# A change to a kernel

A Trainium2 kernel in raw Bass. Each change is traced through the code before it is run; then its result is given, and at the end why.

## The inputs

From the reference program:

~~~python
D_MODEL = 1024
BATCH = 1
SEQ = 1024
DEPTH = 1
DEC_BATCH = 8
DEC_SEQ = 4
PAST_LEN = 256
PAGE_SIZE = 128
N_HEADS_A = D_MODEL // 256
HEAD_DIM_A = 128
WIDTH_A = N_HEADS_A * HEAD_DIM_A
CONV_W = 4
DELTA_CHUNK = 64
WINDOWS = (128, 512, 2048)
DILATIONS = (1, 4, 16)
N_GROUPS = 3
HEADS_PER_GROUP = D_MODEL // 256
HEAD_DIM_B = 64
N_HEADS_B = N_GROUPS * HEADS_PER_GROUP
WIDTH_B = N_HEADS_B * HEAD_DIM_B
WIDTH_B_OUT = HEADS_PER_GROUP * HEAD_DIM_B
Q_BLOCK = 128
D_FF = 4 * D_MODEL
IN_SPLITS = (3 * WIDTH_A, WIDTH_A, N_HEADS_A, N_HEADS_A, WIDTH_B, WIDTH_B, WIDTH_B, D_MODEL, D_MODEL)
N_IN = 3 * WIDTH_A + WIDTH_A + 2 * N_HEADS_A + 3 * WIDTH_B + 2 * D_MODEL
EPS = 1e-6
kernel_name = 'dilated_delta_hybrid_step'
_drawn_inputs = setup_inputs
def setup_inputs(seed: int = 0) -> dict:
    key = jax.random.key(seed)
    ks = jax.random.split(key, 20)
    f32 = jnp.float32
    def nrm(k, shape, s=1.0):
        return jax.random.normal(k, shape, f32) * s
    wl = [min(w, PAST_LEN) for w in WINDOWS]
    dt = jnp.exp(jax.random.uniform(ks[11], (DEPTH, N_HEADS_A), f32,
                                    float(np.log(1e-3)), float(np.log(1e-1))))
    return {
        'x_prompt': nrm(ks[0], (BATCH, SEQ, D_MODEL)),
        'x_sample': nrm(ks[1], (DEC_BATCH, DEC_SEQ, D_MODEL)),
        'cache_win0': nrm(ks[2], (DEPTH, DEC_BATCH, wl[0], 2, HEADS_PER_GROUP, HEAD_DIM_B)),
        'cache_win1': nrm(ks[3], (DEPTH, DEC_BATCH, wl[1], 2, HEADS_PER_GROUP, HEAD_DIM_B)),
        'cache_win2': nrm(ks[4], (DEPTH, DEC_BATCH, wl[2], 2, HEADS_PER_GROUP, HEAD_DIM_B)),
        'state_delta': nrm(ks[5], (DEPTH, DEC_BATCH, N_HEADS_A, HEAD_DIM_A, HEAD_DIM_A), 0.3),
        'state_conv': nrm(ks[6], (DEPTH, DEC_BATCH, CONV_W - 1, 3 * WIDTH_A)),
        'norm1': 1.0 + nrm(ks[7], (DEPTH, D_MODEL), 0.02),
        'w_in': nrm(ks[8], (DEPTH, D_MODEL, N_IN), D_MODEL ** -0.5),
        'conv_w': nrm(ks[9], (DEPTH, CONV_W, 3 * WIDTH_A), CONV_W ** -0.5),
        'a_log': jnp.log(jax.random.uniform(ks[10], (DEPTH, N_HEADS_A), f32, 1.0, 16.0)),
        'dt_bias': dt + jnp.log(-jnp.expm1(-dt)),
        'gnorm_a': 1.0 + nrm(ks[12], (DEPTH, HEAD_DIM_A), 0.02),
        'w_br_a': nrm(ks[13], (DEPTH, WIDTH_A, D_MODEL), WIDTH_A ** -0.5),
        'w_br_b': nrm(ks[14], (DEPTH, WIDTH_B_OUT, D_MODEL), WIDTH_B_OUT ** -0.5),
        'w_out': nrm(ks[15], (DEPTH, D_MODEL, D_MODEL), D_MODEL ** -0.5),
        'norm2': 1.0 + nrm(ks[16], (DEPTH, D_MODEL), 0.02),
        'w_up': nrm(ks[17], (DEPTH, D_MODEL, D_FF), D_MODEL ** -0.5),
        'w_down': nrm(ks[18], (DEPTH, D_FF, D_MODEL), D_FF ** -0.5),
        'final_norm': 1.0 + nrm(ks[19], (D_MODEL,), 0.02),
    }
def setup_inputs(seed=0):
    import zlib
    import numpy as np
    out = dict(_drawn_inputs(seed))
    spreads = {}
    factors = {'gnorm_a': 8.0, 'norm2': 3.264, 'final_norm': 2.848}
    for name, (base, spread) in spreads.items():
        noise = np.random.default_rng([zlib.crc32(name.encode()), seed]).standard_normal(out[name].shape)
        drawn = base * np.exp(spread * noise) if base else spread * noise
        out[name] = jnp.asarray(drawn.astype(out[name].dtype))
    for name, factor in factors.items():
        out[name] = (out[name] * factor).astype(out[name].dtype)
    return out
~~~

## The kernel

This version passes the check below. Parts that the changes do not touch are left out, as marked.

~~~python
from contextlib import ExitStack
import numpy as np
import concourse.bass as bass
from concourse import mybir
F32, F32R = mybir.dt.float32, mybir.dt.float32r
ALU, ACT, AX = mybir.AluOpType, mybir.ActivationFunctionType, mybir.AxisListType
P = 128
D, DFF = 1024, 4096
TP, NSEQ, TSEQ = 1024, 8, 4
TS = NSEQ * TSEQ
T = TP + TS
NG, TN = 3, (TP + NSEQ * TSEQ) // 3
KD = D // P
# ... lines 14 to 97 left out
def build(nc, a):
    ctx = ExitStack()
    with ctx:
# ... lines 101 to 118 left out
        WH, WL = sb("WH", [P, 2, KD, P], F32R), sb("WL", [P, 2, KD, P], F32R)
# ... lines 120 to 125 left out
        dense = [ctx.enter_context(nc.psum_tensor(f"dense{t}", [P, 512], F32)) for t in range(NG)]
        work = [ctx.enter_context(nc.psum_tensor(f"work{t}", [P, 512], F32)) for t in range(5)]
        w_in = a["w_in"][0].rearrange("(k p) n -> p k n", p=P)
        tiles9 = [(TN * g + P * k, P if k < 2 else TN - 2 * P) for g in range(NG) for k in range(3)]
        chV, chA, chG = (Chain(sem(n)) for n in ("own_vector", "own_scalar", "own_pool"))
        V, A, G, PE = nc.vector, nc.scalar, nc.gpsimd, nc.tensor
# ... lines 132 to 138 left out
        def split_hi(act, n0, n, loads, k=KD, raw=Wraw):
# ... lines 140 to 142 left out
            if n == 2:
                act.wait_ge(sem("ab_done"), NG)
            A.activation(WH[:, s, 0:k], raw[:, s, 0:k], ACT.Copy).then_inc(sem("w_hi"), 1)
        def split_lo(pool, n0, n, k=KD, raw=Wraw):
            s = n0 % 2
            pool.wait_ge(sem("w_hi"), n + 1)
            G.tensor_tensor(WL[:, s, 0:k], raw[:, s, 0:k], WH[:, s, 0:k].bitcast(F32),
                            ALU.subtract).then_inc(sem("w_split"), 1)
        def product(n0, t, out, xH, xL, k0=0, nk=KD, before_last=None):
            s = n0 % 2
            cols = slice(TN * t, TN * t + TN)
            for k in range(nk):
                if k == nk - 1 and before_last:
                    before_last()
                for i, (w, x) in enumerate(((WH, xH), (WH, xL), (WL, xH))):
                    ins = PE.matmul(out[:, 0:TN], w[:, s, k0 + k, :], x[:, k, cols],
                                    start=(k == 0 and i == 0), stop=(k == nk - 1 and i == 2))
            return ins
        def job(pe, n0, n, t, xH=None, xL=None, before_last=None):
            if t == 0:
                pe.wait_ge(sem("w_split"), n + 3)
            pe.wait_ge(sem(f"d_free{t}"), n)
# ... lines 165 to 171 stand in the diff
        def again(name):
            return sem(AGAIN[name][0])
        def wait_again(eng, name, n):
            eng.wait_ge(again(name), AGAIN[name][1] + n)
        def apart(eng):
            eng.sem_inc(sem("apart"), 1)
        def part(pe, n0, n, p):
# ... lines 179 to 183 left out
            for i, (w, x) in enumerate(((WH, hH), (WH, hL), (WL, hH))):
# ... lines 185 to 194 left out
        def fill_pair(act, n0, n, it, c, before):
            x, t = c // NG, c % NG
# ... lines 197 to 238 left out
        def start_pool(pool):
# ... lines 240 to 242 left out
            for t in range(NG):
                pool.sem_inc(sem(f"d_free{t}"), 1)
            G.memset(xs[0:1, 0, 0:P], 1.0)
            G.memset(ones[:], 1.0).then_inc(sem("zeroed"), 1)
            G.memset(ab_v[:], 0.0).then_inc(sem("zeroed"), 1)
            G.memset(row_t[:], 0.0).then_inc(sem("zeroed"), 1)
            G.memset(ssk[:], 0.0)
            G.memset(at[:], 0.0).then_inc(sem("zeroed"), 1)
            pool.wait_ge(sem("w_hi"), 1)
            G.tensor_tensor(WH[:, 0, :, TS:2 * TS], Wraw[:, 0, :, 0:TS], WH[:, 0, :, 0:TS].bitcast(F32), ALU.subtract).then_inc(sem("w_split"), 1)
# ... lines 253 to 297 left out
        def start_vector(dve):
# ... lines 299 to 302 left out
            def scaled(m):
                n = tiles9[m][1]
                dve.wait_ge(sem("root"), m + 1)
                chV.link(dve, V.reciprocal(rx[0:n, m:m + 1], rx[0:n, m:m + 1]))
                if m >= 2:
                    dve.wait_ge(sem("turned"), 2 * (m - 1))
                V.scalar_tensor_tensor(out=xs[0:n, m % 2], in0=xt[0:n, m % 6], scalar=rx[0:n, m:m + 1], in1=norm1_b[0:n, :],
                                       op0=ALU.mult, op1=ALU.mult).then_inc(sem("x_scaled"), 1)
            def low(m):
                c, n = tiles9[m]
                for half in range(2):
                    dve.wait_ge(sem("h_hi"), 2 * m + half + 1)
                    k4 = slice(4 * half, 4 * half + 4)
                    V.tensor_tensor(hL[:, k4, c:c + n], tile_of(bank_of(m, half), n), hH[:, k4, c:c + n].bitcast(F32),
                                    ALU.subtract).then_inc(sem("h_lo"), 1)
# ... lines 318 to 321 left out
            scaled(0)
            for m in range(1, 3):
                mean(m)
                scaled(m)
# ... lines 326 to 328 left out
            scaled(3)
            mean(4)
            for m in range(3, 9):
                if m < 8:
                    scaled(m + 1)
# ... lines 334 to 336 left out
        def start_tensor(pe):
# ... lines 338 to 356 left out
            for t in range(NG):
                pe.wait_ge(sem("h_lo"), 6 * t + 6)
                cols = slice(TN * t, TN * t + TN)
                for n, out in ((N_AB, work[4]), (N_HEAD, dense[t])):
# ... lines 361 to 365 left out
                    terms = ((WH, hH), (WH, hL), (WL, hH)) if n else ((WH, hH), (WH, hL))
                    for k in range(KD):
                        for i, (w, x) in enumerate(terms):
# ... lines 369 to 425 left out
        S_OUT = slice(TS, 2 * TS)
# ... lines 427 to 438 left out
        def ab_pool(pool):
            split_lo(pool, N_HEAD + 1, N_HEAD + 1)
            pool.wait_ge(sem("h_lo"), 18)
            G.memset(osum[:], 0.0).then_inc(sem("zeroed"), 1)
# ... lines 443 to 479 left out
        def ab_rows(dve):
# ... lines 481 to 484 left out
            for lo, n, w in ((0, NCH, P), (TP, NSEQ, TSEQ)):
                x = row_t[0:8, lo:lo + n * w].rearrange("p (c i) -> p c i", i=w)
                y = row_t[64:72, lo:lo + n * w].rearrange("p (c i) -> p c i", i=w)
                ins = V.tensor_tensor(y, x[:, :, w - 1:w].to_broadcast([8, n, w]), x, ALU.subtract)
                chV.link(dve, ins)
            V.memset(col[:, NCH], 0.0).then_inc(sem("rows_ready"), 1)
        def ab_cols(dve):
            for i, (lo, hi) in enumerate(((0, 5), (5, 8))):
# ... lines 493 to 498 left out
        def ab_tensor(pe):
# ... lines 500 to 502 left out
            for t, (c, n) in enumerate(tokens):
# ... lines 504 to 508 left out
        def head_sync(sp, h, first=False):
# ... lines 510 to 550 left out
        def head_pool(pool, h):
# ... lines 552 to 562 left out
            for s in range(2):
                G.tensor_tensor(at_lvl[s], at[:, 0:NCH], masks[:, 1 + s:2 + s].to_broadcast([P, NCH, P]), ALU.mult).then_inc(sem("lvl_made"), 1)
            G.memset(t64[:], 0.0).then_inc(sem("lvl_made"), 1)
# ... lines 566 to 568 left out
            G.tensor_tensor(wm, nw[:, TP:T].rearrange("p (o i) -> p o i", o=1).to_broadcast([P, NSEQ, TS]), own_row[:], ALU.mult).then_inc(sem("smp_made"), 1)
            G.tensor_tensor(qm, qg[:, TP:T].rearrange("p (o i) -> p o i", o=1).to_broadcast([P, NSEQ, TS]), own_row[:], ALU.mult).then_inc(sem("smp_made"), 1)
            G.tensor_tensor(kdm, kd[0:TS, NCH:NCH + 1].to_broadcast([TS, NSEQ, P]),
# ... lines 572 to 718 left out
        def head_vector(dve, h):
# ... lines 720 to 830 left out
            V.tensor_tensor(small8[:, 1], at[0:TS, NCH, 0:TS], work[3][0:TS, 0:TS], ALU.subtract).then_inc(sem("s8_read"), 1)
            dve.wait_ge(sem("z_done"), 4 * h + 1)
            V.scalar_tensor_tensor(out=t32[:, :, 0:16], in0=t16[:], scalar=halves[:, 0:1], in1=work[1][:, 0:NCH * 16].rearrange("p (t i) -> p t i", i=16),
                                   op0=ALU.mult, op1=ALU.subtract).then_inc(sem("tt_set"), 1)
# ... lines 835 to 1112 left out
        def filled(act, g, i, n, skip=0, upto=99):
            groups = range(parts_done(g, n - 1) // KD if n else 0, (parts_done(g, n) if n < 15 else 24 * NFILL[g]) // KD)
            for c in groups[skip:upto]:
# ... lines 1116 to 1119 left out
                else:
                    x, t = c // NG, c % NG
                    dst = gb_d[bass.ds(4 * (g - 1) + 2 * i + x, 1)].rearrange("o p t -> (o p) t")
                    fill_out(act, n0 + x, n0 + x + per * i, t, c % 2, before + c // 2, dst)
                if c % NG == NG - 1:
                    j = c // NG + 2
# ... lines 1126 to 1132 left out
        def att_sync(sp, g, i, first=False):
# ... lines 1134 to 1170 left out
        def att_pool(pool, g, i):
            it = 2 * g + i
            if it == 0:
                pool.wait_ge(sem("o_turned"), 3 * NH + 1)
                G.memset(q_smp[:].rearrange("p b c -> p (b c)"), 0.0).then_inc(sem("own_zeroed"), 1)
# ... lines 1176 to 1182 left out
                act.wait_ge(sem("own_zeroed"), 1)
# ... lines 1184 to 1261 left out
        def att_vector(dve, g, i):
# ... lines 1263 to 1280 left out
            def prob_read(n):
                w, k0 = is_wide(g, n) + 1, n % 2 if g == 2 else 0
                dve.wait_ge(sem("pt_done"), NCH * it + (n + 1 if g < 2 else n // 2 * 2 + 2))
                V.tensor_copy(prob_t[:, n % 2, :, 0:w], work[2][:].rearrange("p (e k q) -> p e k q", e=2, k=2)[:, :, k0:k0 + w]).then_inc(sem("pt_read"), 1)
            def lowest(n):
                dve.wait_ge(sem("scores"), NCH * it + n + 1)
# ... lines 1287 to 1291 left out
            for m in range(NPAIR + 1):
# ... lines 1293 to 1301 left out
                if m:
                    dve.wait_ge(sem("pv_done"), NPAIR * it + m)
# ... lines 1304 to 1311 left out
            dve.wait_ge(sem("pt_s"), it + 1)
            V.tensor_copy(pt_smp[:, 0:2 * ncache(g)], work[2][:, 0:2 * ncache(g)])
            V.tensor_copy(prob_st[:], work[3][0:TS, 2 * P:4 * P].rearrange("p (r x) -> p r x", r=2)).then_inc(sem("pt_s_read"), 1)
# ... lines 1315 to 1323 left out
        def att_tensor(pe, g, i):
# ... lines 1325 to 1340 left out
            def prob_turned(n):
# ... lines 1342 to 1346 left out
                ins.then_inc(sem("pt_done"), 1)
            def scored(n):
# ... lines 1349 to 1352 left out
                ins.then_inc(sem("scores"), 1)
            for m in range(NPAIR + 1):
# ... lines 1355 to 1387 left out
                if m:
# ... lines 1389 to 1401 left out
                    ins.then_inc(sem("pv_done"), 1)
# ... lines 1403 to 1422 left out
            ins.then_inc(sem("pt_s"), 1)
            for n in range(12, 14):
                fill_parts(n)
            pe.wait_ge(sem("pt_s_read"), it + 1)
# ... lines 1427 to 1452 left out
        x1 = sb("x1", [P, KD, T], F32, sc_x)
# ... lines 1454 to 1460 left out
        summed = sb("summed", [P, NG, 2, TN], F32, sc_c)
        sc_c.close()
        flat = x1[:].rearrange("p k t -> p (k t)")
# ... lines 1464 to 1477 left out
        KH, TH, QN = KD // 2, T // 2, T // 4
        NU = DFF // (2 * P)
        room = sb("room", [P, 3 * T + NT9 * P - T], F32, sc_u)
        sc_b = ExitStack()
        bH, bL = sb("bH", [P, 3, KH, TH], F32R, sc_b), sb("bL", [P, 3, KH, TH], F32R, sc_b)
# ... lines 1483 to 1485 left out
        u_in = flat.rearrange("p (g k t) -> p g k t", g=NG, k=KD)
        x_odd, t_odd = (parts[:, x].rearrange("p m h t -> p (m h t)") for x in (0, 1))
        uH, uL = hH, hL
        tH, tL = (x[:].rearrange("p k t -> p (k t)").rearrange("p (o k t) -> p o k t", o=4, k=KH) for x in (hH, hL))
# ... lines 1490 to 1492 left out
        T_AT = {"P6": 0, "P4": 1, "P5": 2, "P7": 3}
        B_AT = {"P1": 0, "P2": 1, "P3": 2}
        END_ORDER = ("P1", "P6", "P4", "P5", "P7", "P2", "P3")
        S1, S3, S2, S4 = 1, 2, 3, 4
        BANKS = {"P1": (dense[0], dense[1]), "P2": (dense[0], dense[1]), "P3": (work[3], work[4]), "P4": (work[3], work[4]),
                 "P5": (dense[2], work[0]), "P6": (work[1], work[2]), "P7": (work[1], work[2])}
        W_BLOCK = {"P1": (0, 0), "P2": (0, 1), "P3": (0, 1), "P6": (0, 0), "P4": (1, 1), "P7": (1, 0)}
        def order_of(p):
            return ("P1", "P3", "P2", "P5", "P6", "P4", "P7") if p < NU - 1 else END_ORDER
        def split_of(p):
            return ("P1", "P2", "P3", "P5", "P6", "P4", "P7") if p < NU - 1 else END_ORDER
        def raw_of(p):
            return (Wraw if p % 2 else Wnext)[:].rearrange("p m (k h) d -> p m h k d", h=2)
        def w_operand(p, name):
            if name == "P5":
                return s_first
            m, h = W_BLOCK[name]
            return raw_of(p)[:, m, h]
        def ring(x, p, name):
            s = (7 * p + split_of(p).index(name) + 2) % 4
            return x[:].rearrange("p s k d -> p (s k) d")[:, KH * s:KH * s + KH]
        def x_operand(name):
            return (bH[:, B_AT[name]], bL[:, B_AT[name]]) if name in B_AT else (tH[:, T_AT[name]], tL[:, T_AT[name]])
        def u_part(p, name, c):
            return 14 * p + 2 * order_of(p).index(name) + c + 1
        def quarters(k):
# ... lines 1519 to 1525 stand in the diff
            return x.rearrange("p (h t) -> p h t", h=2)
        xcol = room[:, 0:NT9 * P].rearrange("p (t d) -> p t d", d=P)
        sq_in, sq_sum = room[:, NT9 * P:NT9 * P + T], room[:, NT9 * P + T:NT9 * P + 2 * T]
        rms2 = sq_sum.rearrange("p (g t) -> p g t", g=NG)
        held = sq_in.rearrange("p (x c t) -> p x c t", x=2, c=2)
# ... lines 1531 to 1541 left out
        LAST = [(m, t) for m in range(2) for t in range(NG)] + [(m, t) for t in range(NG) for m in range(2, KD)]
# ... lines 1543 to 1559 left out
        def end_sync(sp):
# ... lines 1561 to 1568 left out
            sp.wait_ge(sem("pv_done"), NPAIR * 6)
# ... lines 1570 to 1581 left out
            def branch_gates(i, j):
                b = 2 * i + j
                sp.wait_ge(sem("summed"), 3 * b + 3)
                for x, src in enumerate((ga_d, gb_d)):
# ... lines 1586 to 1591 left out
            for j in range(2):
                for t in range(NG):
# ... lines 1594 to 1604 left out
            def up_load(p):
                for m in range(2):
                    sp.dma_start((Wraw if p % 2 else Wnext)[:, m], w_up[:, :, (2 * p + m) * P:(2 * p + m + 1) * P]).then_inc(again(f"uw_in{p % 2}"), 16)
            def x1_store(o):
                sp.wait_ge(sem("x1_made"), 3 * o + 9)
                sp.dma_start(x1_d[o], x1[:, o]).then_inc(again("x1_out"), 16)
# ... lines 1611 to 1617 left out
            def x1_load(o, n, name):
                sp.dma_start(x1f[:, o:o + n], x1_d[o:o + n].rearrange("k p t -> p k t")).then_inc(again(name), 16)
            def u_load(q, t):
                for s in range(3):
                    wait_again(sp, f"u_out{s}", 2 * sets_stored(q, s))
                sp.dma_start(u_in[:, t], u_d[q * KD:q * KD + KD].rearrange("k p t -> p k t")[:, :, TN * t:TN * t + TN]).then_inc(again(f"u_in{t}"), 16)
# ... lines 1624 to 1642 left out
            for p in range(NU):
                if p + 2 < NU:
                    wait_again(sp, "uw_lo", 7 * p + 7)
                    up_load(p + 2)
                if p == NU - 2:
                    wait_again(sp, "uw_lo", 7 * p + 7)
                    for m in range(2):
                        down_load(0, m)
                if p == NU - 1:
# ... lines 1652 to 1656 left out
                    wait_again(sp, "uw_lo", 7 * NU)
                    down_load(0, 2)
                    wait_again(sp, "u_part", u_part(p, "P3", 1))
                    x1_load(4, 2, "x1_in4")
                for c in range(2):
                    k = 2 * p + c
                    wait_again(sp, "u_squared", k + 1)
# ... lines 1664 to 1671 stand in the diff
                    u_load(0, p - 6)
            for q in range(0, 4):
                for m in range(8):
                    if q or m >= 3:
                        down_load(q, m)
                    if 2 <= m < 2 + NG and q < 3:
# ... lines 1678 to 1687 left out
                k = min(n, TP - c)
                sp.dma_start(a["y_prompt"][0, c:c + k], y_tile(j)[0:k]).then_inc(sem(y_sems[min(j % 6, 3)][0]), 16)
            sp.wait_ge(sem("cache_out"), 16 * 6 * 4)
            for x, (name, before) in enumerate(y_sems):
                sp.wait_ge(sem(name), before + 16 * (2, 2, 3, 3)[x])
# ... lines 1693 to 1699 stand in the diff
                return t_odd[:, TH * half:TH * half + TH].rearrange("p (k t) -> p k t", k=1)
            return x1_t(name)[:, k]
        def end_pool(pool):
            def up_lo(x):
                p, name = x // 7, split_of(x // 7)[x % 7]
                wait_again(pool, "uw_hi", x + 1)
                G.tensor_tensor(ring(WL, p, name), w_operand(p, name), ring(WH, p, name).bitcast(F32), ALU.subtract).then_inc(again("uw_lo"), 1)
# ... lines 1707 to 1710 left out
            G.memset(ones_all[:], 1.0).then_inc(sem("zeroed"), 1)
            split_lo(pool, N_BR, N_BR, 6)
            split_lo(pool, N_BR + 1, N_BR + 1, 6)
            for i in range(0, KD // 2):
                for j in range(2):
                    n0, b = N_BR + j, 2 * i + j
                    for t in range(NG):
                        pool.wait_ge(sem("h_hi"), 3 * b + t + 19)
                        cols = slice(TN * t, TN * t + TN)
                        G.tensor_tensor(hL[:, bass.ds(b, 1), cols], summed[:, t:t + 1, 0], hH[:, bass.ds(b, 1), cols].bitcast(F32), ALU.subtract).then_inc(sem("h_lo"), 1)
                    split_lo(pool, n0, n0 + 2 + 2 * i)
            for i in range(0, KD // 2):
                for j in range(2):
                    n0, o = N_OUT + j, 2 * i + j
# ... lines 1725 to 1739 stand in the diff
                split_lo(pool, n, n, raw=Wnext if n < N_MLP + 2 else Wraw)
            for m in range(6):
                pool.wait_ge(sem("w_hi"), N_LAST + m + 3)
                G.tensor_tensor(wdL[:, m], Wraw[:, (N_LAST + m) % 2], wdH[:, m].bitcast(F32), ALU.subtract).then_inc(sem("w_split"), 1)
        def end_scalar(act):
# ... lines 1745 to 1779 left out
            def branch(i, last):
                for j in range(2):
# ... lines 1782 to 1784 left out
                    for t in range(NG):
# ... lines 1786 to 1794 left out
            def scaled(o):
                wait_again(act, "x1_out", 16 * o + 16)
                act.wait_ge(sem("h_lo"), 43 + o)
                act.wait_ge(sem("x1_squared"), o + 2)
                A.activation(x1[:, bass.ds(o, 1)], x1[:, bass.ds(o, 1)], ACT.Copy, scale=vec[:, bass.ds(NORM2 + o, 1)]).then_inc(again("g_set"), 1)
            def up_hi(x):
                p, name = x // 7, split_of(x // 7)[x % 7]
                if x < 4:
                    act.wait_ge(sem("d_done"), 3 * (N_MLP + x // 2))
                else:
                    pp, before = (x - 4) // 7, split_of((x - 4) // 7)[(x - 4) % 7]
                    wait_again(act, "u_part", u_part(pp, before, 1))
                if name in ("P1", "P2", "P4"):
                    wait_again(act, f"uw_in{p % 2}", 32 * (p // 2) + 32)
                else:
                    wait_again(act, "w_sums", 4 * p + {"P5": S1, "P7": S3, "P6": S2, "P3": S4}[name])
                A.activation(ring(WH, p, name), w_operand(p, name), ACT.Copy).then_inc(again("uw_hi"), 1)
            def t_hi(name, i):
                k = T_CUTS[name][i]
                A.activation(tH[:, T_AT[name], k], t_source(name, k), ACT.Copy).then_inc(again("t_hi"), 1)
            def part_copy(p, name, c):
                wait_again(act, "u_part", u_part(p, name, c))
                if p:
                    wait_again(act, "part_used", 14 * p - 14 + (5 + 2 * c if name == "P1" else 3 + c))
                A.activation(held[:, name != "P1", c], BANKS[name][c][:, 0:QN], ACT.Copy).then_inc(again("part_read"), 1)
# ... lines 1820 to 1822 left out
            def first_pair():
                A.activation(x_odd, x1[:, KD - 1], ACT.Copy, scale=vec[:, NORM2 + KD - 1:NORM2 + KD]).then_inc(again("g_set"), 1)
                wait_again(act, "t_sum", 4)
                act.wait_ge(sem("d_done"), 3 * N_MLP + 3)
                t_hi("P5", 0)
                copies(0, "P1")
                t_hi("P5", 1)
# ... lines 1830 to 1852 stand in the diff
                    if o < KD - 2:
                        split_hi(act, n0, n0 + 2 + 2 * i, (n0 + 2) // 2 + 5 + i)
                    elif j:
                        up_hi(2)
                    act.wait_ge(sem("x1_made"), 3 * o + 9)
                    act.wait_ge(sem("sq_added"), o + 1)
                    apart(act)
                    x = x1[:, bass.ds(o, 1)]
                    if j:
                        A.activation(bH[:, 1:3, i], halves_of(x1[:, o]), ACT.Copy, scale=vec[:, bass.ds(NORM2 + o, 1)]).then_inc(sem("h_hi"), 1)
                    else:
                        A.activation(bH[:, 0, i], x1[:, o, 0:TH], ACT.Copy, scale=vec[:, bass.ds(NORM2 + o, 1)]).then_inc(sem("h_hi"), 1)
# ... lines 1865 to 1871 left out
            def pair(p):
                def more(*ops):
                    for x in ops:
                        up_hi(7 * p + x)
# ... lines 1876 to 1884 left out
            def end_pair(p):
                copies(p, "P1")
                up_hi(7 * p + 4)
                up_hi(7 * p + 5)
                copies(p, "P4")
                up_hi(7 * p + 6)
            for p in range(NU - 1):
                pair(p)
            end_pair(NU - 1)
            def down_hi(n):
                if n == N_MLP:
                    wait_again(act, "u_part", u_part(NU - 1, "P7", 1))
                elif n == N_MLP + 1:
                    wait_again(act, "u_part", u_part(NU - 1, "P3", 1))
                split_hi(act, n, n, n // 2 + 5, raw=Wnext if n < N_MLP + 2 else Wraw)
            def u_hi(q, t, half):
                act.wait_ge(sem("u_made"), 6 * q + 2 * t + half + 1)
                if q:
                    done(act, N_MLP + 8 * q - 1, t)
                else:
# ... lines 1905 to 1915 stand in the diff
                    if m == 7:
                        for t in range(NG):
                            for half in range(2):
                                u_hi(q + 1, t, half)
# ... lines 1920 to 1947 left out
        def share_args(dve, stat, share, low):
            chV.link(dve, V.tensor_tensor(low, stat[:, :, 0, :, :, HB + 1], stat[:, :, 1, :, :, HB + 1], ALU.min))
            chV.link(dve, V.tensor_tensor(low, low, stat[:, :, 2, :, :, HB + 1], ALU.min))
            for g in range(3):
                ins = V.tensor_tensor(share[:, :, g], low, stat[:, :, g, :, :, HB + 1], ALU.subtract)
# ... lines 1953 to 1964 left out
        def end_vector(dve):
            def oa_low(x):
                dve.wait_ge(sem("oa_hi"), x + 1)
                V.tensor_tensor(oaL[:, 2 * x:2 * x + 2], oa_in[:, 2 * x:2 * x + 2], oaH[:, 2 * x:2 * x + 2].bitcast(F32), ALU.subtract).then_inc(sem("oa_split"), 1)
# ... lines 1969 to 1977 left out
            def ob_low(t):
# ... lines 1979 to 1982 left out
                V.tensor_tensor(ob_cols(obL, t), work[3 + t % 2][:, 0:2 * P].rearrange("p (k t) -> p k t", k=2)[:, :, 0:n],
                                ob_cols(obH, t).bitcast(F32), ALU.subtract).then_inc(sem("ob_split"), 1)
# ... lines 1985 to 2001 left out
            for i in range(0, KD // 2):
                for j in range(2):
                    n0, b = N_BR + j, 2 * i + j
                    dve.wait_ge(sem("gates_set"), b + 1)
                    for t in range(NG):
                        cols = slice(TN * t, TN * t + TN)
# ... lines 2008 to 2018 left out
            def x_sum(out, x, y):
                chV.link(dve, V.tensor_tensor(out, x, y, ALU.subtract))
            def t_first(k):
                wait_again(dve, "g_set", 2 * k + 1)
                return V.tensor_tensor(x1[:, 2 * k, 0:TH], x1[:, 2 * k, TH:T], x1[:, 2 * k, 0:TH], ALU.subtract)
            def t_rest(k):
                wait_again(dve, "g_set", 2 * k + 2)
                x_sum(x1[:, 2 * k, TH:T], x1[:, 2 * k + 1, TH:T], x1[:, 2 * k, TH:T])
                x_sum(x1[:, 2 * k + 1, TH:T], x1[:, 2 * k + 1, TH:T], x1[:, 2 * k, 0:TH])
                return V.tensor_tensor(x1[:, 2 * k + 1, 0:TH], x1[:, 2 * k + 1, TH:T], x1[:, 2 * k + 1, 0:TH], ALU.subtract)
            def w_sum(p, out, x, y, op):
                V.tensor_tensor(out, x, y, op).then_inc(again("w_sums"), 1)
            def w_first(p):
                w = raw_of(p)
                wait_again(dve, f"uw_in{p % 2}", 32 * (p // 2) + 32)
                if p:
                    wait_again(dve, "uw_lo", 7 * (p - 1) + 4)
                w_sum(p, s_first, w[:, 1, 0], w[:, 1, 1], ALU.add)
                wait_again(dve, "w_sums", 4 * p + S1)
                w_sum(p, w[:, 1, 0], w[:, 0, 0], w[:, 1, 0], ALU.subtract)
            def w_second(p):
                w = raw_of(p)
                wait_again(dve, "w_sums", 4 * p + S3)
                wait_again(dve, "uw_lo", 7 * p + 1)
                w_sum(p, w[:, 0, 0], s_first, w[:, 0, 0], ALU.subtract)
            def w_third(p):
                w = raw_of(p)
                wait_again(dve, "w_sums", 4 * p + S2)
                wait_again(dve, "uw_lo", 7 * p + split_of(p).index("P2") + 1)
                w_sum(p, w[:, 0, 1], w[:, 0, 1], w[:, 0, 0], ALU.subtract)
            for i in range(0, KD // 2):
                for j in range(2):
                    n0, o = N_OUT + j, 2 * i + j
                    if j and i:
# ... lines 2053 to 2063 stand in the diff
                        dve.wait_ge(sem("x_cols"), 3 * o + t + 2)
                        x = x1[:, bass.ds(o, 1), c:c + n]
                        V.tensor_tensor(x, x, work[t][:, 0:n].rearrange("p (o t) -> p o t", o=1), ALU.add).then_inc(sem("x1_made"), 1)
                    dve.wait_ge(sem("h_hi"), o + 43)
                    if j:
                        V.scalar_tensor_tensor(out=bL[:, 1:3, i], in0=halves_of(x1[:, o]), scalar=vec[:, bass.ds(NORM2 + o, 1)],
                                               in1=bH[:, 1:3, i].bitcast(F32), op0=ALU.mult, op1=ALU.subtract).then_inc(sem("h_lo"), 1)
                    else:
                        V.scalar_tensor_tensor(out=bL[:, 0, i], in0=x1[:, o, 0:TH], scalar=vec[:, bass.ds(NORM2 + o, 1)],
                                               in1=bH[:, 0, i].bitcast(F32), op0=ALU.mult, op1=ALU.subtract).then_inc(sem("h_lo"), 1)
            def t_lo(nth, name, i):
# ... lines 2075 to 2089 stand in the diff
                ins.then_inc(again("part_used"), 1)
                wait_again(dve, "part_used", 14 * p + nth)
            def pair(p):
                sets = [quarters(2 * p + c) for c in range(2)]
                def bank(name, c):
                    return BANKS[name][c][:, 0:QN]
                def c11(c, x, nth):
                    wait_again(dve, "u_part", u_part(p, "P2", c))
                    used(V.tensor_tensor(x[:, 0, 0], held[:, 0, c], bank("P2", c), ALU.add), p, nth)
                def u3(c, x, nth):
                    wait_again(dve, "u_part", u_part(p, "P7", c))
                    used(V.tensor_tensor(x[:, 1, 0], x[:, 1, 1], bank("P7", c), ALU.add), p, nth)
                    used(V.tensor_tensor(x[:, 1, 1], x[:, 1, 0], bank("P5", c), ALU.add), p, nth + 1)
                def squares():
                    for x in sets:
                        x = x.rearrange("p m h t -> p (m h t)")
                        V.scalar_tensor_tensor(out=x, in0=x, scalar=0.0, in1=x, op0=ALU.max, op1=ALU.mult).then_inc(again("u_squared"), 1)
# ... lines 2107 to 2112 left out
                if p == NU - 1:
                    for c, x in enumerate(sets):
                        set_free(c)
                        wait_again(dve, "u_part", u_part(p, "P6", c))
                        wait_again(dve, "part_read", 4 * p + 1 + c)
                        used(V.tensor_tensor(x[:, 1, 1], held[:, 0, c], bank("P6", c), ALU.add), p, 1 + c)
                    w_third(p)
                    for c, x in enumerate(sets):
                        wait_again(dve, "u_part", u_part(p, "P5", c))
                        used(V.tensor_tensor(x[:, 0, 1], x[:, 1, 1], bank("P5", c), ALU.add), p, 3 + c)
# ... lines 2123 to 2143 stand in the diff
                    set_free(c)
                    wait_again(dve, "part_read", 4 * p + 1 + c)
                    c11(c, x, 1 + c)
                for c, x in enumerate(sets):
                    wait_again(dve, "u_part", u_part(p, "P5", c))
                    wait_again(dve, "part_read", 4 * p + 3 + c)
                    used(V.tensor_tensor(x[:, 0, 1], held[:, 1, c], bank("P5", c), ALU.add), p, 3 + c)
# ... lines 2151 to 2161 stand in the diff
                    chV.link(dve, V.reciprocal(rms2[:, p - 2], rms2[:, p - 2]))
                if p + 1 < NU - 1:
                    w_third(p + 1)
                for c, x in enumerate(sets):
                    u3(c, x, 9 + 3 * c)
                    used(V.tensor_tensor(x[:, 1, 0], x[:, 1, 0], bank("P4", c), ALU.subtract), p, 11 + 3 * c)
                squares()
            def mean_square(t):
                dve.wait_ge(sem("sq_total"), t + 1)
                V.tensor_scalar(rms2[:, t], dense[t % 2][:, 0:TN], 1.0 / D, EPS, ALU.mult, ALU.add).then_inc(again("rms_read"), 1)
                wait_again(dve, "rms_read", t + 1)
            def u_scaled(q, t):
                wait_again(dve, f"u_in{t}", 16 * q + 16)
                for half in range(2):
                    k = slice(KH * half, KH * half + KH)
                    V.tensor_tensor(u_in[:, t, k], u_in[:, t, k], rms2[:, t:t + 1].to_broadcast([P, KH, TN]), ALU.mult).then_inc(sem("u_made"), 1)
            def u_low(q, t, half):
                k = slice(KH * half, KH * half + KH)
                dve.wait_ge(sem("u_hi"), u_at(q, t, half))
                V.tensor_tensor(uL[:, k, TN * t:TN * t + TN], u_in[:, t, k], uH[:, k, TN * t:TN * t + TN].bitcast(F32), ALU.subtract).then_inc(sem("u_lo"), 1)
            for p in range(NU):
                pair(p)
            for q in range(3):
                for m in range(8):
                    if q == 0 and m % 2 == 0 and m < 6:
                        wait_again(dve, ("x1_in", "x1_in2", "x1_in4")[m // 2], 16 if m else 32)
                    for t in range(NG):
# ... lines 2189 to 2191 left out
                        if m == 7:
                            for half in range(2):
                                u_low(q + 1, t, half)
                    if 4 <= m < 4 + NG:
# ... lines 2196 to 2201 left out
            def normed(p):
                j, k0, nk, x, bank = y_part(p)
                n, cols = tiles9[j][1], slice(P * k0, P * k0 + P * nk)
# ... lines 2205 to 2243 left out
        def end_tensor(pe):
# ... lines 2245 to 2259 left out
            for t in range(NG):
# ... lines 2261 to 2264 left out
            for t in range(NG):
                pe.wait_ge(sem("ob_split"), NCH + t // 2)
                product(N_BR, t, work[t], obH, obL, NH, 2).then_inc(sem("d_done"), 1)
            for i in range(0, KD // 2):
                for j in range(2):
# ... lines 2270 to 2273 left out
                    for t in range(NG):
# ... lines 2275 to 2278 left out
            for i in range(0, KD // 2):
                for j in range(2):
                    n0, o = N_OUT + j, 2 * i + j
                    for t in range(NG):
# ... lines 2283 to 2285 left out
                    for t, (c, n) in enumerate(tokens):
# ... lines 2287 to 2289 left out
            def bank_free(p, name, c):
                first = p == NU - 1
                if name == "P2":
                    wait_again(pe, "part_read", 4 * p + 1 + c)
                elif name == ("P3" if first else "P4"):
                    wait_again(pe, "part_read", 4 * p + 3 + c)
                elif name == "P7":
                    wait_again(pe, "part_used", 14 * p + (1 + c if first else 5 + 2 * c))
                elif p:
                    wait_again(pe, "part_used", 14 * p - 14 + (1 + c if name == "P1" else {"P6": 9, "P5": 10, "P3": 11, "P4": 11}[name] + 3 * c))
                    if p == 2 and name == "P1":
                        wait_again(pe, "rms_read", 3)
                elif name == "P1":
                    pe.wait_ge(sem(f"d_free{c}"), N_MLP)
                elif name == "P5":
                    pe.wait_ge(sem("d_free2"), N_MLP)
                    pe.wait_ge(sem("x1_made"), 3 * KD + 6)
            def strassen(p, name, c, k0=0, k1=KH):
                if c == 0 and k0 == 0:
                    wait_again(pe, "uw_lo", 7 * p + split_of(p).index(name) + 1)
                if k0 == 0:
                    bank_free(p, name, c)
                xH, xL = x_operand(name)
                wH, wL = ring(WH, p, name), ring(WL, p, name)
                cols = slice(QN * c, QN * c + QN)
                for k in range(k0, k1):
# ... lines 2316 to 2327 stand in the diff
                if k1 == KH:
                    ins.then_inc(again("u_part"), 1)
            def square_sum(t):
                PE.matmul(dense[t % 2][:, 0:TN], ones_all[:, :], sq_sum[:, TN * t:TN * t + TN], start=True, stop=True).then_inc(sem("sq_total"), 1)
            for p in range(NU):
                for name in order_of(p):
# ... lines 2334 to 2341 left out
                    if p == 1 and name == "P5":
                        pe.wait_ge(sem("sq_added"), KD + 1)
                        wait_again(pe, "part_used", 14 * p + 2)
                        for t in range(2):
                            square_sum(t)
                    if p == 1 and name == "P4":
                        wait_again(pe, "rms_read", 1)
                        square_sum(2)
            for q in range(3):
                for m in range(8):
                    n = N_MLP + m + 8 * q
                    for t in range(NG):
                        if t == 0:
# ... lines 2355 to 2361 stand in the diff
                            for i, (w, x) in enumerate(((WH, uH), (WH, uL), (WL, uH))):
                                ins = PE.matmul(dense[t][:, 0:TN], w[:, n % 2, k], x[:, k, TN * t:TN * t + TN], start=(k == 0 and i == 0), stop=(k == KD - 1 and i == 2))
                        ins.then_inc(sem("d_done"), 1)
            def y_turn(p):
# ... lines 2366 to 2378 left out
            for idx, (m, t) in enumerate(LAST):
# ... lines 2380 to 2383 left out
                wh, wl = (x[:, (N_LAST + m) % 2] for x in (WH, WL)) if m < 2 else (x[:, m - 2] for x in (wdH, wdL))
                out, cols = dense[idx % 3], slice(TN * t, TN * t + TN)
                pe.wait_ge(sem(f"d_free{idx % 3}"), N_LAST + idx // 3)
                for k in range(KD):
# ... lines 2388 to 2390 left out
                    for i, (w, x) in enumerate(((wh, hH), (wh, hL), (wl, hH))):
# ... lines 2392 to 2468 left out
~~~

## The check

Each version is built for the chip and then run in the instruction-level simulator with its race detector on. The run must end, and the outputs must be finite and agree with the reference within bounds. A version can fail by a data race, a semaphore race, a deadlock, NaN or inf, wrong values, a read of memory that it has not written, or a refusal by the build. The simulator fills memory that was never written with NaN and refuses most reads of bytes that still belong to an earlier tile. The race detector takes semaphore waits and drains, with what follows from them, as order. Queue order serves between TensorE's matmuls and transposes, except in the row-tile case below; on another engine it does not order a compute instruction's write after an earlier compute instruction's read, whatever the distance. It also counts as data races, when nothing orders them, two engines on one PSUM bank and 32-partition quadrant, reads included; two matmuls from different row tiles of one tiling mode into one bank and quadrant; and two Pool instructions in which different Q7 cores both read or both write the same 16 partitions, the cores being counted from each operand's start partition. A wait on an engine's compute instruction covers its earlier compute instructions. Most reads of SBUF or PSUM bytes last written under another tensor's name are refused, padding included.

## Change 1, to the kernel above

~~~diff
--- before.py
+++ after.py
@@ -165,7 +165,7 @@
             product(n0, t, dense[t], hH if xH is None else xH, hL if xL is None else xL, before_last=before_last).then_inc(sem("d_done"), 1)
         AGAIN = {"u_part": ("kct_done", 20), "part_read": ("kct_read", 20), "part_used": ("o_read_t", 24), "w_sums": ("pt_read", 48),
                  "uw_hi": ("exps", 96), "uw_lo": ("own_zeroed", 1), "u_squared": ("akv_set", 12), "t_hi": ("aq_set", 12),
-                 "t_lo": ("pt_s_read", 6), "t_lo_pool": ("pv_done", 24), "t_sum": ("pt_done", 48), "g_set": ("scores", 48), "rms_read": ("pt_s", 6),
+                 "t_lo": ("pt_s_read", 6), "t_sum": ("pt_done", 48), "g_set": ("scores", 48), "rms_read": ("pt_s", 6),
                  "uw_in0": ("x_in0", 32), "uw_in1": ("x_in1", 32), "u_out0": ("x_in2", 48), "u_out1": ("x_in3", 16),
                  "u_out2": ("x_in4", 16), "x1_out": ("x_in5", 16), "x1_in": ("s0_loaded", 64), "x1_in2": ("own_in", 192), "x1_in4": ("diag_in", 64), "u_in0": ("raw_in", 96),
                  "u_in1": ("bias_in", 192), "u_in2": ("cache_in", 320)}
@@ -1519,7 +1519,7 @@
             x = room[:, 0:4 * QN] if k % 3 == 2 else parts[:, k % 3].rearrange("p m h t -> p (m h t)")
             return x.rearrange("p (m h t) -> p m h t", m=2, h=2)
         def u_at(q, t, half):
-            return 6 * q + (2 * t + half if q else 3 * half + t) + 1
+            return 6 * q + (2 * t + half if q else (0, 2, 1, 3, 4, 5)[2 * t + half]) + 1
         def sets_stored(q, s):
             return 16 * sum(k % 3 == s for k in range(8 * q + 8))
         def halves_of(x):
@@ -1664,8 +1664,7 @@
                     for m in range(2):
                         sp.dma_start(halves_of(u_d[2 * p + m])[:, :, QN * c:QN * c + QN], quarters(k)[:, m]).then_inc(again(f"u_out{k % 3}"), 8 * 2)
                 if p == 6:
-                    wait_again(sp, "t_lo", 6)
-                    wait_again(sp, "t_lo_pool", 1)
+                    wait_again(sp, "t_lo", 8)
                     wait_again(sp, "x1_out", 16 * KD)
                     sp.wait_ge(sem("x1_squared"), KD + 1)
                 if 6 <= p < 6 + NG:
@@ -1693,7 +1692,7 @@
         def x1_t(name):
             o, half = {"P5": (0, 0), "P7": (0, 1), "P4": (1, 0), "P6": (1, 1)}[name]
             return x1[:].rearrange("p (k e) (h t) -> p e h k t", e=2, h=2)[:, o, half]
-        T_CUTS = {"P5": (slice(0, 2), slice(2, 4)), "P6": (slice(3, 4), slice(0, 3)), "P4": (slice(3, 4), slice(0, 3)), "P7": (slice(0, 4),)}
+        T_CUTS = {"P5": (slice(0, 2), slice(2, 4)), "P6": (slice(0, 3), slice(3, 4)), "P4": (slice(0, 3), slice(3, 4)), "P7": (slice(0, 2), slice(2, 4))}
         def t_source(name, k):
             if name in ("P4", "P6") and k.start == KH - 1:
                 half = name == "P6"
@@ -1725,15 +1724,12 @@
                     if o < KD - 2:
                         split_lo(pool, n0, n0 + 2 + 2 * i)
                     if o == KD - 1:
-                        for x in range(6):
+                        for x in range(3):
                             up_lo(x)
-                        for i, k in enumerate(T_CUTS["P7"]):
-                            wait_again(pool, "t_hi", 7 + i)
-                            G.tensor_tensor(tL[:, T_AT["P7"], k], t_source("P7", k), tH[:, T_AT["P7"], k].bitcast(F32), ALU.subtract).then_inc(again("t_lo_pool"), 1)
-                        up_lo(6)
                     pool.wait_ge(sem("x1_squared"), o + 2)
                     G.tensor_tensor(sq_sum, sq_sum, sq_of(o), ALU.add).then_inc(sem("sq_added"), 1)
                     pool.wait_ge(sem("sq_added"), o + 2)
+            wait_again(pool, "uw_lo", 7)
             for x in range(7, 7 * NU):
                 up_lo(x)
             for n in range(N_MLP, N_LAST + 2):
@@ -1830,23 +1826,25 @@
                 up_hi(3)
                 copies(0, "P3")
                 up_hi(4)
+                t_hi("P6", 0)
                 wait_again(act, "t_sum", 5)
-                for i in range(2):
-                    t_hi("P6", i)
+                t_hi("P6", 1)
                 up_hi(5)
+                t_hi("P4", 0)
+                wait_again(act, "t_sum", 6)
+                t_hi("P4", 1)
+                up_hi(6)
+                t_hi("P7", 0)
                 wait_again(act, "t_sum", 7)
-                for i in range(2):
-                    t_hi("P4", i)
-                t_hi("P7", 0)
-                up_hi(6)
+                t_hi("P7", 1)
             for i in range(0, KD // 2):
                 for j in range(2):
                     n0, o = N_OUT + j, 2 * i + j
-                    if o:
-                        scaled(o - 1)
                     if o == KD - 1:
                         for x in range(2):
                             up_hi(x)
+                    if o:
+                        scaled(o - 1)
                     for t in range(NG):
                         done(act, n0 + 2 * i, t)
                         A.activation(x1[:, bass.ds(o, 1), TN * t:TN * t + TN], dense[t][:, 0:TN].rearrange("p (o t) -> p o t", o=1), ACT.Copy).then_inc(sem(f"d_free{t}"), 1)
@@ -1905,11 +1903,13 @@
                     wait_again(act, "u_part", u_part(NU - 1, ("P4", "P7")[half], 1))
                 k = slice(KH * half, KH * half + KH)
                 A.activation(uH[:, k, TN * t:TN * t + TN], u_in[:, t, k], ACT.Copy).then_inc(sem("u_hi"), 1)
-            for t in range(NG):
-                u_hi(0, t, 0)
+            u_hi(0, 0, 0)
+            u_hi(0, 1, 0)
             down_hi(N_MLP)
-            for t in range(NG):
-                u_hi(0, t, 1)
+            u_hi(0, 0, 1)
+            u_hi(0, 1, 1)
+            u_hi(0, 2, 0)
+            u_hi(0, 2, 1)
             down_hi(N_MLP + 1)
             for q in range(3):
                 for m in range(8):
@@ -2053,11 +2053,11 @@
                         chV.link(dve, t_first(i - 1))
                         t_rest(i - 1).then_inc(again("t_sum"), 1)
                     if o == KD - 1:
-                        wait_again(dve, "t_sum", 3)
-                        t_first(i).then_inc(again("t_sum"), 1)
                         w_first(0)
                         w_second(0)
                         w_third(0)
+                        wait_again(dve, "t_sum", 3)
+                        t_first(i).then_inc(again("t_sum"), 1)
                     for t in range(NG):
                         dve.wait_ge(sem(f"d_free{t}"), n0 + 1 + 2 * i)
                     for t, (c, n) in enumerate(cuts):
@@ -2075,15 +2075,23 @@
                 k = T_CUTS[name][i]
                 wait_again(dve, "t_hi", nth)
                 V.tensor_tensor(tL[:, T_AT[name], k], t_source(name, k), tH[:, T_AT[name], k].bitcast(F32), ALU.subtract).then_inc(again("t_lo"), 1)
+            def w_low(x):
+                name = split_of(0)[x]
+                wait_again(dve, "uw_hi", x + 1)
+                wait_again(dve, "uw_lo", x)
+                V.tensor_tensor(ring(WL, 0, name), w_operand(0, name), ring(WH, 0, name).bitcast(F32), ALU.subtract).then_inc(again("uw_lo"), 1)
             wait_again(dve, "g_set", KD)
             V.tensor_tensor(t_odd[:, TH:T], x_odd[:, TH:T], x1[:, KD - 2, 0:TH], ALU.subtract).then_inc(again("t_sum"), 1)
             t_lo(1, "P5", 0)
             wait_again(dve, "t_sum", 5)
             V.tensor_tensor(t_odd[:, 0:TH], t_odd[:, TH:T], x_odd[:, 0:TH], ALU.subtract).then_inc(again("t_sum"), 1)
+            w_low(3)
             t_lo(2, "P5", 1)
-            V.tensor_tensor(x1[:, KD - 2, TH:T], x_odd[:, TH:T], x1[:, KD - 2, TH:T], ALU.subtract).then_inc(again("t_sum"), 1)
+            w_low(4)
             t_lo(3, "P6", 0)
             t_lo(4, "P6", 1)
+            V.tensor_tensor(x1[:, KD - 2, TH:T], x_odd[:, TH:T], x1[:, KD - 2, TH:T], ALU.subtract).then_inc(again("t_sum"), 1)
+            w_low(5)
             t_lo(5, "P4", 0)
             t_lo(6, "P4", 1)
             def used(ins, p, nth):
@@ -2123,21 +2131,22 @@
                     u_low(0, 0, 0)
                     u_low(0, 1, 0)
                     for c, x in enumerate(sets):
-                        u3(c, x, 5 + 3 * c)
+                        c11(c, x, 5 + 4 * c)
+                        if c:
+                            u_low(0, 0, 1)
+                        u3(c, x, 6 + 4 * c)
                         wait_again(dve, "part_read", 4 * p + 3 + c)
-                        used(V.tensor_tensor(x[:, 1, 0], x[:, 1, 0], held[:, 1, c], ALU.subtract), p, 7 + 3 * c)
+                        used(V.tensor_tensor(x[:, 1, 0], x[:, 1, 0], held[:, 1, c], ALU.subtract), p, 8 + 4 * c)
+                    u_low(0, 1, 1)
                     u_low(0, 2, 0)
-                    u_low(0, 0, 1)
-                    for c, x in enumerate(sets):
-                        c11(c, x, 11 + c)
-                    u_low(0, 1, 1)
                     for c, x in enumerate(sets):
                         wait_again(dve, "u_part", u_part(p, "P3", c))
                         used(V.tensor_tensor(x[:, 0, 1], x[:, 0, 1], bank("P3", c), ALU.add), p, 13 + c)
                     u_low(0, 2, 1)
                     squares()
                     return
-                w_first(p + 1)
+                if p:
+                    w_first(p + 1)
                 if 8 <= p < 8 + NG:
                     u_scaled(0, p - 8)
                 for c, x in enumerate(sets):
@@ -2151,11 +2160,18 @@
                 if p == 1:
                     for t in range(2):
                         mean_square(t)
-                w_second(p + 1)
+                if p:
+                    w_second(p + 1)
                 for c, x in enumerate(sets):
                     wait_again(dve, "u_part", u_part(p, "P6", c))
                     used(V.tensor_tensor(x[:, 1, 1], held[:, 0, c], bank("P6", c), ALU.add), p, 5 + 2 * c)
                     used(V.tensor_tensor(x[:, 0, 1], x[:, 0, 1], x[:, 1, 1], ALU.add), p, 6 + 2 * c)
+                if p == 0:
+                    w_low(6)
+                    t_lo(7, "P7", 0)
+                    t_lo(8, "P7", 1)
+                    w_first(1)
+                    w_second(1)
                 if p == 1:
                     mean_square(2)
                 if 2 <= p < 2 + NG:
@@ -2316,12 +2332,9 @@
                     if p == c == 0:
                         if name in ("P1", "P3") and k in (0, KH - 1):
                             pe.wait_ge(sem("h_lo"), 42 + KD - (k == 0 or name == "P1"))
-                        if name == "P5" and k % 2 == 0:
-                            wait_again(pe, "t_lo", 1 + k // 2)
-                        if name in ("P6", "P4") and k == 0:
-                            wait_again(pe, "t_lo", 4 if name == "P6" else 6)
-                        if name == "P7" and k == 0:
-                            wait_again(pe, "t_lo_pool", 1)
+                        for i, cut in enumerate(T_CUTS[name] if name in T_AT else ()):
+                            if k == cut.start:
+                                wait_again(pe, "t_lo", 2 * ("P5", "P6", "P4", "P7").index(name) + i + 1)
                     for i, (w, x) in enumerate(((wH, xH), (wH, xL), (wL, xH))):
                         ins = PE.matmul(BANKS[name][c][:, 0:QN], w[:, k], x[:, k, cols], start=(k == 0 and i == 0),
                                         stop=(k == KH - 1 and i == 2))
@@ -2355,7 +2368,7 @@
                             pe.wait_ge(sem("w_split"), n + 3)
                         pe.wait_ge(sem(f"d_free{t}"), n)
                         if q == m == 0 and t < 2:
-                            wait_again(pe, "part_used", 14 * NU - 3 + t)
+                            wait_again(pe, "part_used", 14 * NU - 9 + 4 * t)
                         for k in range(KD):
                             if m == 0 and k % KH == 0:
                                 pe.wait_ge(sem("u_lo"), u_at(q, t, k // KH))
~~~

### Trace

1. Hunks in diff order.
- `AGAIN`: entry `t_lo_pool` (pv_done, 24) dropped.
- `u_at`: q = 0 order of the six `u_hi`/`u_lo` steps altered.
- `end_sync`: `t_lo` 8 replaces `t_lo` 6 plus `t_lo_pool` 1.
- `T_CUTS`: P6 and P4 cut 0:3, 3:4; P7 cut 0:2, 2:4.
- `end_pool`: keeps `up_lo` 0..2, loses 3..6 and P7's low part, then waits `uw_lo` 7.
- `end_scalar`: `first_pair` reordered; `up_hi(0)`, `up_hi(1)` go before `scaled(6)`; first `u_hi` steps reordered.
- `end_vector`: `t_first(3)` goes after `w_third(0)`; new `w_low(3..6)`, `t_lo(7)`, `t_lo(8)`; `w_first(1)`, `w_second(1)` move in pair 0; the last pair is reordered and renumbered.
- `end_tensor`: `t_lo` waits come from `T_CUTS`; `part_used` wait becomes `14 * NU - 9 + 4 * t`.

2. Is `uw_lo` now raced by two engines? Pool makes 1, 2, 3. `w_low(3)` waits `uw_lo` 3, and `w_low(4..6)` wait 4, 5, 6. Pool waits 7 before `up_lo(7)` makes 8. Every increment is ordered after the one before, so each threshold has one meaning.

3. WL ring slots, `s = (7p + idx + 2) % 4`. x = 3 takes slot 1, 4 takes 2, 5 takes 3, 6 takes 0, 7 takes 1. `w_low(3)` waits `uw_hi` 4; `up_hi(3)` waited `d_done` 3*(N_MLP+1), the same value that `first_pair` uses before overwriting hH. Slots for 4, 5, 6 were read by P1, P2, P3. `up_hi(4..6)` wait for the `u_part` of those products, so Vector inherits it through `uw_hi`. Operands: P5 reads `s_first` (rewritten by `w_first(1)` after `uw_lo` 4), P6 reads block (0,0), P4 (1,1), P7 (1,0). `up_load(2)` overwrites Wnext only after `uw_lo` 7, which is `w_low(6)`. Closed.

4. `t_hi` order on ScalarE: P5 gives 1, 2; P6 gives 3, 4; P4 gives 5, 6; P7 gives 7, 8. Vector's `nth` arguments match. TensorE waits `2 * index + i + 1`: P5 1 at k=0 and 2 at k=2; P6 3 at k=0 and 4 at k=3; P4 5, 6; P7 7 at k=0 and 8 at k=2. They match as well.

5. Sources. `t_source` takes `t_odd` for P4/P6 when `k.start == KH - 1`, true of `slice(3, 4)`. P6's k=3 is `t_odd[TH:T]`, made by `t_sum` 5 and waited. P4's k=3 is `t_odd[0:TH]`, made by `t_sum` 6 and waited. P7's k=3 is `x1[:, 6, TH:T]`, now `t_sum` 7 and waited before `t_hi("P7", 1)`. `t_hi("P7", 0)` reads x1 rows 0 and 2 only, so the concurrent update of row 6 does not touch it. P6's and P4's first cuts read odd rows 1, 3, 5, finished by `t_sum` 3.

6. Is a same-engine order lost by moving `t_first(3)` after the w sums? It writes `x1[:, 6, 0:TH]`, read by Vector for `t_sum` 5. Formerly the `w_sums` waits covered it. The Trainium skill ("VectorE: DVE Perf Modes") says the drain does not make a same-engine read-after-write safe. Now: the `x1_made` additions for o=7 follow `t_first`; ScalarE waits `x1_made` 3*7+9 before its `h_hi`; Vector waits `h_hi` 7+43 before going on. That covers `t_first`. Closed.

7. Overlap of `x_odd`/`t_odd` with `quarters(0)`/`quarters(1)`, both in `parts`. T = 1056, QN = 264. `c11(0)` writes columns 0..263 of `x_odd`, last read by the `t_sum` 6 operation. `t_lo(6)` waited `t_hi` 6, which followed `t_sum` 6. The `t_sum` 7 operation, moved later, reads `x_odd[TH:T]`; the first write there is x[1,1] at P6, after `used` of `c11(0)` waited for its own completion, covering everything earlier on Vector. `c11(1)` writes `t_odd[0:264]`, read by `t_lo(6)`: covered by the same `used` wait.

8. Deadlock in the o = 7 prologue. Vector's `w_second(0)` needs `uw_lo` 1, then `w_third(0)` needs 2. These need Pool's `up_lo(0)`, `up_lo(1)` and ScalarE's `up_hi(0)`, `up_hi(1)`, which wait `d_done` 3*N_MLP (the o=6 job) and `uw_in0`. Nothing there waits for Vector's o=7 work. `t_first(3)` needs `g_set` 7, from `scaled(6)` just after the two `up_hi`; `scaled(6)` needs `h_lo` 49, made at o=6. `up_hi(2)` needs `w_sums` 4, already issued before Vector's additions. No cycle.

9. Deadlock in pair 0, order P1 P3 P2 P5 P6 P4 P7. `w_low(3)` lets P5 go and needs only `up_hi(3)`. `w_low(4)` needs `up_hi(4)`, which waits P1. `w_low(5)` needs `up_hi(5)`, which waits P2. P2 needs the P1 copies on ScalarE, earlier in its queue. Vector reaches P6's sums after `t_lo(6)`; P6 needs `uw_lo` 5 and `t_lo` 4, both earlier. Then `w_low(6)` needs `up_hi(6)`, which waits P3. P7 needs `uw_lo` 7, `t_lo` 7 and 8, and `part_used` 5 and 7, all before Vector's `u3`. `w_second(1)` needs `uw_lo` 8, so `up_hi(7)`, whose waits are P5 and `uw_in1`. `w_third(1)` needs 9, so `up_hi(8)`, which waits P6. The body of ScalarE's `pair` is left out; its printed helper shows no wait on a Vector step later than these.

10. `u_at` for q=0: (t,half) (0,0)=1, (1,0)=2, (0,1)=3, (1,1)=4, (2,0)=5, (2,1)=6. ScalarE issues exactly this order around `down_hi`. Vector's `u_low` calls: (0,0), (1,0), (0,1), (1,1), (2,0), (2,1). Same. Half 0 covers slots P6, P4 of hH and is guarded by `u_part` of P4; half 1 covers P5, P7 and is guarded by P7. `down_hi(N_MLP)` waits P7, `down_hi(N_MLP + 1)` waits P3.

11. Last pair counts: P6 1, 2; P5 3, 4; c=0: `c11` 5, `u3` 6, 7, subtraction 8; c=1: 9, 10, 11, 12; P3 13, 14. Total 14. Does Vector's wait for P2 before P7's sums stall? END_ORDER places P7 before P2. P2 needs `part_read` only, and P3 needs the P4 copies. `u_low(0, 0, 1)` needs `u_hi` 3, after `down_hi(N_MLP)`, which waits P7 and a load that `end_sync` issues at p=14. No cycle.

12. Down projection banks. t=0: 14*16-9 = 215 = 14*15+5, `c11(0)` reading dense[0]. t=1: 219 = 14*15+9, `c11(1)` reading dense[1]. dense[2] held P5 for c=0, read last by `u3(0)` at count 7. TensorE reaches t=2 after the t=1 wait for 9, so it is covered, though no wait names it.

13. `end_sync` at p=6: `t_lo` 8 covers all Vector reads of x1 and, through `t_hi` 8, ScalarE's up to that one; the wait for `x1_squared` `KD + 1` covers its squares. `w_low` has the operand form that Pool used and that `t_lo` uses on Vector, all in SBUF, all 128 partitions. Dropping the alias leaves no printed user of `t_lo_pool`.

14. No fault was found. The riskiest new accesses are `w_low`'s ring writes, closed by `wait_again(dve, "uw_hi", x + 1)` with the `uw_lo` x chain, and the reuse of dense[2], closed by the t=1 `part_used` wait. The residual risk is in left-out lines, chiefly ScalarE's `pair` and TensorE's splitting of products. The version is expected to pass.

Verdict before the run: it passes the check (chance of passing: 87 in 100).

### Result

The version passed the check. It also gave the right result on a Trainium2 chip.

## Why change 1 passed

A near version failed with a semaphore race:

~~~text
SemaphoreRace: DVE (I-6427) increments semaphore 166:own_zeroed from 4 to 5 and is not ordered after PE (I-15941)'s wait for it >= 4, which can be met by Pool (I-1165) (incremented it to 4) and also by this update: on hardware the wait may pass after either.
~~~

From that version to this one:

~~~diff
--- before.py
+++ after.py
@@ -2079,4 +2079,5 @@
                 name = split_of(0)[x]
                 wait_again(dve, "uw_hi", x + 1)
+                wait_again(dve, "uw_lo", x)
                 V.tensor_tensor(ring(WL, 0, name), w_operand(0, name), ring(WH, 0, name).bitcast(F32), ALU.subtract).then_inc(again("uw_lo"), 1)
             wait_again(dve, "g_set", KD)
~~~

`uw_lo` now has two producers. Pool makes 1 to 3 (`for x in range(3):`), and Vector's `w_low(3)` to `w_low(6)` make 4 to 7. TensorE reads a count as "this split of WL is done".

The alias adds 1, so `own_zeroed` 4 is `uw_lo` 3. That is the count P3 waits for, since `split_of(0).index("P3") + 1` is 3.

The near version lacked `wait_again(dve, "uw_lo", x)`. Its message shows DVE taking `own_zeroed` from 4 to 5, unordered with a PE wait for >= 4 that Pool's increment should meet; likely these are `w_low(3)`, P3's wait and `up_lo(2)`. `w_low(3)` then waited only for `uw_hi` 4, which ScalarE can reach while Pool still works on `up_lo(2)`. Two Pool increments and one from Vector would then let P3 read an unfinished WL slot.

With the added line Vector cannot add the fourth until Pool's third has landed. The waits for 4, 5 and 6 do the same for `w_low(4)` to `w_low(6)`, and `wait_again(pool, "uw_lo", 7)` orders the hand-back before `up_lo(7)`.

The rule behind the message: an increment that could meet a wait in another's place must be ordered after that wait, or after the increments that the wait counts. The order itself comes from the code.

The trace in hindsight. Step 2 decided it, by the chain of waits on `uw_lo`.

Step 9 has "needs only `up_hi(3)`". False: `w_low(3)` also waits `uw_lo` 3, so it needs Pool's `up_lo(2)`, and that is the very line the near version lacked. No cycle follows, since `up_lo(2)` needs only `uw_hi` 3.

Step 11 has "P2 needs `part_read` only". False: `strassen` also waits `uw_lo` 7 * 15 + 5 + 1 = 111 for P2 in the last pair.

Steps 9 and 14 left ScalarE's unprinted `pair` body open; the simulator and chip passes show no hang there.

To carry over. When part of a counted series of increments moves from one engine to another, check at each hand-over that the new engine's increment is ordered after the increments before it, or after every wait that it could meet in their place, and likewise the old engine's when it resumes.
